# Hybrid layer: dilated attention, state-space branch, GLU, output projection, gated embedding

A Trainium2 kernel in Tile, and a series of changes to it. Each change is traced through the code, then its result is given.

The kernel splits the fp32 operands of its projections into a high and a low part, and `mm3` accumulates three products per tile in PSUM, first for the `w_in` projections. A state-space branch runs chunk kernels, `tensor_tensor_scan` and a Gelu, and spills its result to DRAM. Attention is the generator `attention()`, which `step` advances between the matmul groups of the value, `glu` and first output projection loops. Most weights pass through tags `wr`, `wh` and `wl`, later split operands through the 24 `pg` pages, and matmul results through four PSUM bank tags with 8 banks in all. The framework records every read and write, issues the semaphore waits, and gives a tile its slot when the earlier holder's last reader is done.

## The inputs

The reference program's inputs, by name, type and shape:

~~~text
x: float32 [1, 1024, 1024]
p: float32 [1, 1, 1024, 256]
mix_norm: float32 [1, 1024]
w_in: float32 [1, 1024, 3072]
q_norm: float32 [1, 64]
k_norm: float32 [1, 64]
lambda_re: float32 [1, 32, 64]
lambda_im: float32 [1, 32, 64]
log_dt: float32 [1, 32]
b_re: float32 [1, 32, 64, 16]
b_im: float32 [1, 32, 64, 16]
c_re: float32 [1, 32, 16, 64]
c_im: float32 [1, 32, 16, 64]
d_skip: float32 [1, 512]
w_glu: float32 [1, 512, 512]
b_glu: float32 [1, 512]
w_out: float32 [1, 1024, 1024]
ple_norm: float32 [1, 1024]
w_ple_gate: float32 [1, 1024, 1024]
w_ple_proj: float32 [1, 256, 1024]
~~~

## The kernel

This version passes the check below.

~~~python
import math
from contextlib import ExitStack
import numpy as np
import concourse.bass as bass
import concourse.tile as tile
from concourse import mybir
from concourse._compat import with_exitstack
F32 = mybir.dt.float32
F32R = mybir.dt.float32r
F16 = mybir.dt.float16
I32 = mybir.dt.int32
AF = mybir.ActivationFunctionType
OP = mybir.AluOpType
AX = mybir.AxisListType
BANKS = {"big": 2, "s": 3, "t": 2, "pv": 1}
PSUM = bass.MemoryType.PSUM
DRAM = bass.MemoryType.DRAM
AHEAD = 3000
RAW = (3, 2)
LE = "QQQQQQQQ"
ATT = 400
GS = 1
OS = (3,) * 16
ORDER = {"s": [(f, n) for n in range(2) for f in range(4)], "a": [(f, n) for f in range(4) for n in range(2)]}
PB = {"prb": (2, 2), "hl": (2, 2), "pt": (3, 2)}
SB = (2, 1, 1, 1, 4, 4, 4, 6)
P = 128
S = 1024
D = 1024
KT = 8
NB = 8
H = 8
G = 32
EPS = 1e-6
MAGIC = 12582912.0
PIO2 = (1.5703125, 4.837512969970703125e-4, 7.54978995489188216e-8)
LN2 = (0.693359375, -2.12194440e-4)
EXPC = (1.9875691500e-4, 1.3981999507e-3, 8.3334519073e-3, 4.1665795894e-2, 1.6666665459e-1, 5.0000001201e-1)
SINC = (-1.9515295891e-4, 8.3321608736e-3, -1.6666654611e-1)
COSC = (2.443315711809948e-5, -1.388731625493765e-3, 4.166664568298827e-2)
@with_exitstack
def hybrid_layer(ctx: ExitStack, tc: tile.TileContext, a: dict, dbg=None):
    nc = tc.nc
    V, A, Q, T = nc.vector, nc.scalar, nc.gpsimd, nc.tensor
    cp = ctx.enter_context(tc.tile_pool(name="cp", bufs=1))
    ps = ctx.enter_context(tc.tile_pool(name="ps", bufs=2, space=PSUM))
    dr = ctx.enter_context(tc.tile_pool(name="dr", bufs=1, space=DRAM))
    def bank(tag, name, shape=(P, 512)):
        return ps.tile(list(shape), F32, tag=tag, name=name, bufs=BANKS[tag])
    def const(name, shape, src):
        t = cp.tile(list(shape), F32, name=name)
        nc.sync.dma_start(t, src)
        return t
    def bcast_rows(ap, n):
        return ap.unsqueeze(0).to_broadcast([P, n])
    u_s = dr.tile([4, 8, P, P], F32, name="u_s")
    k_s = dr.tile([512, 240], F32, name="k_s")
    sg_s = dr.tile([512, S], F32, name="sg_s")
    sa_s = dr.tile([512, S], F32, name="sa_s")
    yg_s = dr.tile([512, S], F32, name="yg_s")
    h_s = dr.tile([D, S], F32, name="h_s")
    def mm3(o, lh, ll, rh, rl, first, last):
        T.matmul(o, lh, rh, start=first, stop=False)
        T.matmul(o, lh, rl, start=False, stop=False)
        T.matmul(o, ll, rh, start=False, stop=last)
    def rsqrt(pool, v, shape, tag):
        y = pool.tile(list(shape), I32, tag=tag + "y", name=tag + "y")
        t = pool.tile(list(shape), F32, tag=tag + "t", name=tag + "t")
        V.tensor_scalar(y, v.bitcast(I32), 1, None, op0=OP.logical_shift_right)
        V.tensor_scalar(y, y, -1.0, float(0x5F3759DF), op0=OP.mult, op1=OP.add)
        f = y.bitcast(F32)
        for _ in range(3):
            V.tensor_tensor(t, f, f, op=OP.mult)
            V.scalar_tensor_tensor(t, t, -0.5, v, op0=OP.mult, op1=OP.mult)
            V.scalar_tensor_tensor(f, t, 1.5, f, op0=OP.add, op1=OP.mult)
        return f
    ident = cp.tile([P, P], F32, name="ident")
    wp = ctx.enter_context(tc.tile_pool(name="wp", bufs=4, side="right"))
    rp = ctx.enter_context(tc.tile_pool(name="rp", bufs=2, side="right"))
    ph1 = ExitStack()
    rawp = [ph1.enter_context(tc.tile_pool(name="raw1", bufs=RAW[0], side="right"))]
    xp = ph1.enter_context(tc.tile_pool(name="xp", bufs=1, side="right"))
    mixn = xp.tile([P, KT], F32, name="mixn")
    nc.sync.dma_start(mixn, a["mix_norm"])
    sp = ExitStack()
    s1 = sp.enter_context(tc.tile_pool(name="s1", bufs=1))
    wbp = sp.enter_context(tc.tile_pool(name="wbp", bufs=2))
    def load_w(pool, src, k, c0, tagp="w", gain=None, nbuf=8, norm=None):
        with tc.high_priority(offset=AHEAD):
            return load_w_(pool, src, k, c0, tagp, gain, nbuf, norm)
    def load_w_(pool, src, k, c0, tagp, gain, nbuf, norm):
        raw = rawp[0].tile([P, 512], F32, tag="wr", name=f"{tagp}r{k}_{c0}")
        nc.sync.dma_start(raw, src[k * P:(k + 1) * P, c0:c0 + 512])
        hi = pool.tile([P, 512], F32R, tag=tagp + "h", name=f"{tagp}h{k}_{c0}", bufs=nbuf)
        lo = pool.tile([P, 512], F32R, tag=tagp + "l", name=f"{tagp}l{k}_{c0}", bufs=nbuf)
        if norm is not None:
            A.activation(ev(f"fro{k}"), raw, AF.Square, scale=mixn[:, k:k + 1], accum_out=norm)
        if gain is None:
            A.activation(hi, raw, AF.Copy)
            (V if k % 2 else Q).tensor_tensor(lo, raw, hi.bitcast(F32), op=OP.subtract)
        else:
            A.activation(hi, raw, AF.Copy, scale=gain)
            V.scalar_tensor_tensor(lo, raw, gain, hi.bitcast(F32), op0=OP.mult, op1=OP.subtract)
        return hi, lo
    xh = [xp.tile([P, S], F32R, name=f"xh{k}") for k in range(KT)]
    xl = [xp.tile([P, S], F32R, name=f"xl{k}") for k in range(KT)]
    rrp = ExitStack()
    rr = rrp.enter_context(tc.tile_pool(name="rr", bufs=1, side="right"))
    rrow = rr.tile([P, S], F32, name="rrow")
    xrp = ExitStack()
    xq = xrp.enter_context(tc.tile_pool(name="xq", bufs=1, side="right"))
    ss = [xq.tile([P, S], F32, name=f"ss{j}") for j in range(2)]
    col = cp.tile([P, 3 * NB], F32, name="col")
    rcol, rsq_, vcol = col[:, 0:NB], col[:, NB:2 * NB], col[:, 2 * NB:3 * NB]
    ones = cp.tile([P, 1], F32, name="ones")
    V.memset(ones, 1.0)
    def stats(parts, name, out_col, out_row):
        t = bank("t", name + "c", (P, NB))
        for b in range(NB):
            for j, s_ in enumerate(parts):
                T.matmul(t[:, b:b + 1], s_[:, b * P:(b + 1) * P], ones,
                         start=j == 0, stop=j == len(parts) - 1)
        V.tensor_scalar(vcol, t, 1.0 / D, EPS, op0=OP.mult, op1=OP.add)
        r = rsqrt(cp, vcol, [P, NB], "rs")
        V.tensor_copy(out_col, r)
        for n in range(2):
            m = bank("t", f"{name}r{n}")
            for b in range(4):
                T.matmul(m[:, b * P:(b + 1) * P], out_col[:, 4 * n + b:4 * n + b + 1].to_broadcast([P, P]),
                         ident, start=True, stop=True)
            V.tensor_copy(out_row[:, n * 512:(n + 1) * 512], m)
    wu = []
    acc = [bank(("big", "big", "s", "s", "s", "pv")[j], f"u{j}") for j in range(6)]
    for k in range(KT):
        xr = xq.tile([P, S], F32, tag="xr", name=f"xr{k}", bufs=4)
        A.dma_start(xr, a["x"][k * P:(k + 1) * P, :])
        wu.append(load_w(wp, a["w_in"], k, 2048))
        if k == 0:
            nc.sync.dma_start(ident, a["ident"])
        for n in range(2):
            c = slice(n * 512, (n + 1) * 512)
            A.activation(xh[k][:, c], xr[:, c], AF.Copy, scale=mixn[:, k:k + 1])
            V.scalar_tensor_tensor(xl[k][:, c], xr[:, c], mixn[:, k:k + 1], xh[k].bitcast(F32)[:, c],
                                   op0=OP.mult, op1=OP.subtract)
        for j in range(6):
            f, n = divmod(j, 2)
            c = slice(n * 512, (n + 1) * 512)
            mm3(acc[j], wu[k][0][:, f * P:(f + 1) * P], wu[k][1][:, f * P:(f + 1) * P],
                xh[k][:, c], xl[k][:, c], k == 0, k == KT - 1)
        if k < 2:
            A.activation(ss[k], xr, AF.Square)
        else:
            A.activation(xr, xr, AF.Square)
            (Q if k % 2 else V).tensor_tensor(ss[k % 2], ss[k % 2], xr, op=OP.add)
    with tc.high_priority(offset=AHEAD):
        stats(ss, "st1", rcol, rrow)
        V.tensor_tensor(rsq_, rcol, rcol, op=OP.mult)
    xrp.close()
    def p16(name):
        return s1.tile([P, G, 16], F32, tag="p16", name=name, bufs=7)
    def par(name, shape, src):
        t = p16(name) if len(shape) == 3 else s1.tile(list(shape), F32, name=name)
        for hf in range(2):
            nc.sync.dma_start(t[hf * 64:(hf + 1) * 64], src)
        return t
    lre = par("lre", [P, G], a["lambda_re"])
    lim = par("lim", [P, G], a["lambda_im"])
    ldt = s1.tile([P, G], F32, name="ldt")
    nc.sync.dma_start(ldt, bcast_rows(a["log_dt"], G))
    bre = par("bre", [P, G, 16], a["b_re"])
    bim = par("bim", [P, G, 16], a["b_im"])
    cre = par("cre", [P, G, 16], a["c_re"])
    cim = par("cim", [P, G, 16], a["c_im"])
    dsk = s1.tile([P, 4], F32, name="dsk")
    nc.sync.dma_start(dsk, a["d_skip"])
    eye16 = s1.tile([P, 16], F32, name="eye16")
    nc.sync.dma_start(eye16, a["eye16"])
    sgn = s1.tile([P, 1], F32, name="sgn")
    V.memset(sgn[0:64], 1.0)
    V.memset(sgn[64:128], -1.0)
    cnt = [0]
    def tmp(shape=(P, G), dt=F32, tag=None, bufs=12):
        cnt[0] += 1
        return s1.tile(list(shape), dt, tag=tag or "tmp", name=f"tmp{cnt[0]}", bufs=bufs)
    def named(n, shape=(P, G)):
        return s1.tile(list(shape), F32, name=n)
    def tt(o, x, y, op):
        V.tensor_tensor(o, x, y, op=op)
        return o
    def ts(o, x, s, op, s2_=None, op2=None):
        if op2 is None:
            V.tensor_scalar(o, x, s, None, op0=op)
        else:
            V.tensor_scalar(o, x, s, s2_, op0=op, op1=op2)
        return o
    def stt(o, x, s, y, op, op2):
        V.scalar_tensor_tensor(o, x, s, y, op0=op, op1=op2)
        return o
    def exp_exact(o, x):
        live = ts(tmp(), x, -87.3, OP.is_ge)
        xc = ts(tmp(), x, -87.3, OP.max, 88.0, OP.min)
        kf = ts(tmp(), xc, 1.4426950408889634, OP.mult, MAGIC, OP.add)
        ts(kf, kf, MAGIC, OP.subtract)
        r = stt(tmp(), kf, -LN2[0], xc, OP.mult, OP.add)
        stt(r, kf, -LN2[1], r, OP.mult, OP.add)
        q = ts(tmp(), r, EXPC[0], OP.mult)
        for c in EXPC[1:]:
            stt(q, q, c, r, OP.add, OP.mult)
        stt(q, q, 1.0, r, OP.add, OP.mult)
        ts(q, q, 1.0, OP.add)
        ki = tmp((P, G), I32, tag="tmpi", bufs=2)
        ts(ki, kf, 127.0, OP.add)
        ts(ki, ki, 23, OP.logical_shift_left)
        tt(q, q, ki.bitcast(F32), OP.mult)
        tt(o, q, live, OP.mult)
        return o
    dt = exp_exact(named("dt"), ldt)
    mag = exp_exact(named("mag"), tt(tmp(), lre, dt, OP.mult))
    th = tt(tmp(), lim, dt, OP.mult)
    kf = ts(tmp(), th, 2.0 / math.pi, OP.mult, MAGIC, OP.add)
    ts(kf, kf, MAGIC, OP.subtract)
    r = stt(tmp(), kf, -PIO2[0], th, OP.mult, OP.add)
    stt(r, kf, -PIO2[1], r, OP.mult, OP.add)
    stt(r, kf, -PIO2[2], r, OP.mult, OP.add)
    z = tt(tmp(), r, r, OP.mult)
    sn = ts(tmp(), z, SINC[0], OP.mult, SINC[1], OP.add)
    tt(sn, sn, z, OP.mult)
    stt(sn, sn, SINC[2], z, OP.add, OP.mult)
    stt(sn, sn, 1.0, r, OP.add, OP.mult)
    cs = ts(tmp(), z, COSC[0], OP.mult, COSC[1], OP.add)
    tt(cs, cs, z, OP.mult)
    stt(cs, cs, COSC[2], z, OP.add, OP.mult)
    stt(cs, cs, -0.5, z, OP.add, OP.mult)
    ts(cs, cs, 1.0, OP.add)
    fl = ts(tmp(), kf, 0.25, OP.mult, -0.375, OP.add)
    ts(fl, fl, MAGIC, OP.add)
    ts(fl, fl, MAGIC, OP.subtract)
    qd = stt(tmp(), fl, -4.0, kf, OP.mult, OP.add)
    hh = ts(tmp(), qd, 2.0, OP.is_ge)
    od = stt(qd, hh, -2.0, qd, OP.mult, OP.add)
    ev = ts(tmp(), od, -1.0, OP.mult, 1.0, OP.add)
    ts(hh, hh, -2.0, OP.mult, 1.0, OP.add)
    so = ts(tmp(), od, -2.0, OP.mult, 1.0, OP.add)
    tt(so, so, hh, OP.mult)
    snr, csr = named("snr"), named("csr")
    t1 = tt(tmp(), cs, od, OP.mult)
    tt(snr, sn, ev, OP.mult)
    tt(snr, snr, t1, OP.add)
    tt(snr, snr, hh, OP.mult)
    tt(t1, sn, od, OP.mult)
    tt(csr, cs, ev, OP.mult)
    tt(csr, csr, t1, OP.add)
    tt(csr, csr, so, OP.mult)
    are, aim = named("are"), named("aim")
    tt(are, mag, csr, OP.mult)
    tt(aim, mag, snr, OP.mult)
    den = tt(tmp(), lre, lre, OP.mult)
    t1 = tt(tmp(), lim, lim, OP.mult)
    tt(den, den, t1, OP.add)
    V.reciprocal(den, den)
    nre = ts(tmp(), are, -1.0, OP.add)
    scr, sci = named("scr"), named("sci")
    tt(scr, nre, lre, OP.mult)
    tt(t1, aim, lim, OP.mult)
    tt(scr, scr, t1, OP.add)
    tt(scr, scr, den, OP.mult)
    ts(scr, scr, sgn, OP.mult)
    tt(sci, aim, lre, OP.mult)
    tt(t1, nre, lim, OP.mult)
    tt(sci, sci, t1, OP.subtract)
    tt(sci, sci, den, OP.mult)
    ts(sci, sci, sgn, OP.mult)
    def bc(x, n):
        return x.unsqueeze(2).to_broadcast([P, G, n])
    ba, bb = p16("ba"), p16("bb")
    w16 = p16("w16")
    Q.tensor_tensor(ba, bre, bc(scr, 16), op=OP.mult)
    tt(w16, bim, bc(sci, 16), OP.mult)
    tt(ba, ba, w16, OP.subtract)
    Q.tensor_tensor(bb, bim, bc(scr, 16), op=OP.mult)
    tt(w16, bre, bc(sci, 16), OP.mult)
    tt(bb, bb, w16, OP.add)
    pa, pb = named("pa", (P, G, 9)), named("pb", (P, G, 9))
    for hf, (x0, y0) in enumerate(((1.0, 0.0), (0.0, -1.0))):
        hs = slice(hf * 64, hf * 64 + 64)
        V.memset(pa[hs, :, 0], x0)
        V.memset(pb[hs, :, 0], y0)
    V.tensor_copy(pa[0:64, :, 1], are[0:64])
    ts(pa[64:128, :, 1], aim[64:128], -1.0, OP.mult)
    ts(pb[0:64, :, 1], aim[0:64], -1.0, OP.mult)
    ts(pb[64:128, :, 1], are[64:128], -1.0, OP.mult)
    def csq(ore, oim, xre, xim, norm=False):
        t = tt(tmp(), xim, xim, OP.mult)
        t2 = tt(tmp(), xre, xre, OP.mult)
        t3 = tt(tmp(), xre, xim, OP.mult)
        tt(ore, t2, t, OP.subtract)
        ts(oim, t3, 2.0, OP.mult)
        if norm:
            t = tt(tmp(), ore, ore, OP.mult)
            t2 = tt(tmp(), oim, oim, OP.mult)
            tt(t, t, t2, OP.add)
            ts(t, t, -0.5, OP.mult, 1.5, OP.add)
            tt(ore, ore, t, OP.mult)
            tt(oim, oim, t, OP.mult)
        return ore, oim
    mre, mim = are, aim
    for m in (1, 2, 4):
        if m > 1:
            mre, mim = csq(named(f"are{m}"), named(f"aim{m}"), mre, mim)
        xa, xb = pa[:, :, 1:m + 1], pb[:, :, 1:m + 1]
        ya, yb = pa[:, :, m + 1:2 * m + 1], pb[:, :, m + 1:2 * m + 1]
        w = tmp((P, G, 4), tag="pw", bufs=2)[:, :, 0:m]
        tt(ya, xa, bc(mre, m), OP.mult)
        tt(w, xb, bc(mim, m), OP.mult)
        tt(ya, ya, w, OP.add)
        tt(yb, xb, bc(mre, m), OP.mult)
        w = tmp((P, G, 4), tag="pw", bufs=2)[:, :, 0:m]
        tt(w, xa, bc(mim, m), OP.mult)
        tt(yb, yb, w, OP.subtract)
    r8 = named("r8")
    tt(r8, mag, mag, OP.mult)
    tt(r8, r8, r8, OP.mult)
    tt(r8, r8, r8, OP.mult)
    e1c, e1s = csr, snr
    for j in range(3):
        e1c, e1s = csq(named(f"ec{j}"), named(f"es{j}"), e1c, e1s, norm=True)
    ebc, ebs = p16("ebc"), p16("ebs")
    eac, eas = named("eac", (P, G, 8)), named("eas", (P, G, 8))
    def table(tc_, ts_, n, c1, s1_):
        V.memset(tc_[:, :, 0], 1.0)
        V.memset(ts_[:, :, 0], 0.0)
        m, c, s = 1, c1, s1_
        while m < n:
            w = w16[:, :, 0:m]
            oc, os_ = tc_[:, :, m:2 * m], ts_[:, :, m:2 * m]
            ss_ = ts(tmp(), s, sgn, OP.mult)
            tt(oc, tc_[:, :, 0:m], bc(c, m), OP.mult)
            tt(w, ts_[:, :, 0:m], bc(ss_, m), OP.mult)
            tt(oc, oc, w, OP.subtract)
            tt(os_, ts_[:, :, 0:m], bc(c, m), OP.mult)
            tt(w, tc_[:, :, 0:m], bc(ss_, m), OP.mult)
            tt(os_, os_, w, OP.add)
            c, s = csq(tmp(tag="sq", bufs=4), tmp(tag="sq", bufs=4), c, s, norm=True)
            m *= 2
        return c, s
    c16, s16 = table(ebc, ebs, 16, e1c, e1s)
    e16c, e16s = named("e16c"), named("e16s")
    V.tensor_copy(e16c, c16)
    V.tensor_copy(e16s, s16)
    table(eac, eas, 8, e16c, e16s)
    def feat_tile(w, f, n, tag, name):
        o = bank(tag, name)
        c = slice(n * 512, (n + 1) * 512)
        for k in range(KT):
            mm3(o, w[k][0][:, f * P:(f + 1) * P], w[k][1][:, f * P:(f + 1) * P],
                xh[k][:, c], xl[k][:, c], k == 0, k == KT - 1)
        return o
    def ev(name, shape=(P, 512)):
        return rp.tile(list(shape), F32, tag="ev", name=name, bufs=4)
    def wa(name, shape, dt=F32):
        return rp.tile(list(shape), dt, tag="wa", name=name, bufs=2)
    def wb(name, shape, dt=F32):
        return wbp.tile(list(shape), dt, tag="wb", name=name, bufs=2)
    for f in range(4):
        ust = [ev(f"ust{f}{e}", (P, 4, P)) for e in range(2)]
        for n in range(2):
            o = acc[2 * f + n] if f < 3 else feat_tile(wu, f, n, "big", f"u{f}{n}")
            v5 = "p (b c e h) -> p e c b h"
            ov, rv = (t_.rearrange(v5, b=4, c=4, e=2) for t_ in (o, rrow[:, n * 512:(n + 1) * 512]))
            for e in range(2):
              with tc.high_priority(offset=AHEAD):
                V.tensor_tensor(ust[e][:, :, n * 64:(n + 1) * 64].rearrange("p c (b h) -> p c b h", b=4),
                                ov[:, e], rv[:, e], op=OP.mult)
        for e in range(2):
            nc.sync.dma_start(u_s[f, 4 * e:4 * e + 4].rearrange("j p k -> p j k"), ust[e])
    s2 = sp.enter_context(tc.tile_pool(name="s2", bufs=2))
    kz = s1.tile([P, 240], F32, name="kz")
    bm = [s1.tile([P, 4, 64], F32, name=f"bm{j}") for j in range(2)]
    Q.memset(kz, 0.0)
    for j in range(2):
        Q.memset(bm[j], 0.0)
    def q4(name, shape=(P, 4, P), tag="tt", bufs=SB[7]):
        return s2.tile(list(shape), F32, tag=tag, name=name, bufs=bufs)
    def over_l(x, n):
        return x.unsqueeze(3).to_broadcast([P, 4, n, 16])
    def over_c(x, n):
        return x.unsqueeze(2).to_broadcast([P, 4, n, 16])
    def ssm_kernels(f):
        wt = s2.tile([P, 8, P], F32, tag="wt", name=f"wt{f}", bufs=SB[1])
        fr = slice(f * P, (f + 1) * P)
        gts, cps = [], []
        kp = bank("pv", f"kp{f}")
        for h2 in range(2):
            gs = slice(8 * f + 4 * h2, 8 * f + 4 * h2 + 4)
            nm = f"_{f}{h2}"
            g = q4("g" + nm, (P, 4, 8, 16), "g", SB[2])
            w = q4("gw" + nm, (P, 4, 9, 16), "cw", SB[3])
            Q.tensor_tensor(g, over_l(pa[:, gs, 0:8], 8), over_c(ba[:, gs], 8), op=OP.mult)
            tt(w[:, :, 0:8], over_l(pb[:, gs, 0:8], 8), over_c(bb[:, gs], 8), OP.mult)
            tt(g, g, w[:, :, 0:8], OP.add)
            cpw = q4("cp" + nm, (P, 4, 9, 16), "cp", SB[4])
            w = q4("cw" + nm, (P, 4, 9, 16), "cw", SB[3])
            Q.tensor_tensor(cpw, over_l(pa[:, gs], 9), over_c(cre[:, gs], 9), op=OP.mult)
            tt(w, over_l(pb[:, gs], 9), over_c(cim[:, gs], 9), OP.mult)
            tt(cpw, cpw, w, OP.add)
            cps.append(cpw)
            for j in range(4):
                A.activation(bm[h2][:, j, 16 * j:16 * j + 16], g[:, j, 0, :], AF.Copy)
            for j in range(4):
                T.matmul(kp[64 * h2:64 * h2 + 64, 0:P], bm[h2][:, j, :],
                         cpw[:, j, 0:8, :].rearrange("p l c -> p (l c)"), start=j == 0, stop=j == 3)
            gp = bank("t", "gp" + nm)
            for j in range(4):
                T.transpose(gp[:, j * P:(j + 1) * P], g[:, j].rearrange("p l c -> p (l c)"), ident)
            gt = q4("gt" + nm, (P, 4, P), "gt", SB[5])
            A.activation(gt, gp.rearrange("p (g s) -> p g s", g=4), AF.Copy)
            gts.append(gt)
        stt(kz[:, 112:128], eye16, dsk[:, f:f + 1], kp[:, 0:16], OP.mult, OP.add)
        A.activation(kz[:, 128:240], kp[:, 16:P], AF.Copy)
        nc.sync.dma_start(k_s[fr], kz)
        for jr in range(8):
            nc.sync.dma_start(wt[16 * jr:16 * jr + 16],
                              k_s[fr, 16 * jr:16 * jr + P].rearrange("(g c) f -> c g f", c=16))
        return gts, cps, wt
    def ssm_inputs(f):
        ut = s2.tile([P, 8, P], F32, tag="ut", name=f"ut{f}", bufs=SB[0])
        nc.sync.dma_start(ut.rearrange("p g k -> p (g k)"), u_s[f].rearrange("j (c g) k -> (j c) (g k)", g=8))
        return ut
    def ssm_scan(f, h2, gts, cps, ut):
        g0 = 8 * f + 4 * h2
        gs = slice(g0, g0 + 4)
        nm = f"_{f}{h2}"
        gt, uth = gts[h2], ut[:, 4 * h2:4 * h2 + 4]
        ec, es = q4("ec" + nm, tag="e", bufs=SB[6]), q4("es" + nm, tag="e", bufs=SB[6])
        def hi_(x):
            return x[:, gs].unsqueeze(3).to_broadcast([P, 4, 8, 16])
        def lo_(x):
            return x[:, gs].unsqueeze(2).to_broadcast([P, 4, 8, 16])
        def v4(x):
            return x.rearrange("p g (a b) -> p g a b", b=16)
        w = q4("ew" + nm)
        Q.tensor_tensor(v4(ec), hi_(eac), lo_(ebc), op=OP.mult)
        tt(v4(w), hi_(eas), lo_(ebs), OP.mult)
        tt(ec, ec, w, OP.subtract)
        w = q4("ex" + nm)
        Q.tensor_tensor(v4(es), hi_(eas), lo_(ebc), op=OP.mult)
        tt(v4(w), hi_(eac), lo_(ebs), OP.mult)
        tt(es, es, w, OP.add)
        vp = bank("s", "vp" + nm)
        for j in range(4):
            T.matmul(vp[:, j * P:(j + 1) * P], gt[:, j, :], uth[:, j, :], start=True, stop=True)
        vp3 = vp.rearrange("p (g k) -> p g k", g=4)
        vs = q4("vs" + nm)
        A.activation(vs[0:64], vp3[64:128], AF.Copy)
        A.activation(vs[64:128], vp3[0:64], AF.Copy)
        w = q4("w" + nm)
        tt(w, vp3, ec, OP.mult)
        Q.tensor_tensor(vs, vs, es, op=OP.mult)
        tt(w, w, vs, OP.add)
        y = q4("y" + nm)
        for j in range(4):
            V.tensor_tensor_scan(y[:, j, :], r8[:, g0 + j:g0 + j + 1].to_broadcast([P, P]), w[:, j, :], 0.0,
                                 op0=OP.mult, op1=OP.add)
        ysw = q4("ysw" + nm)
        A.activation(ysw[0:64], y[64:128], AF.Copy)
        A.activation(ysw[64:128], y[0:64], AF.Copy)
        xpv = q4("xpv" + nm)
        V.memset(xpv[:, :, 0], 0.0)
        n = P - 1
        tt(xpv[:, :, 1:], y[:, :, 0:n], ec[:, :, 0:n], OP.mult)
        Q.tensor_tensor(ysw, ysw, es, op=OP.mult)
        tt(xpv[:, :, 1:], xpv[:, :, 1:], ysw[:, :, 0:n], OP.subtract)
        return xpv
    def ssm_out(f, h2, xpv, ygt, cps, ut, wt):
        cpw, nm = cps[h2], f"_{f}{h2}"
        uth, wth = ut[:, 4 * h2:4 * h2 + 4], wt[:, 4 * h2:4 * h2 + 4]
        yp = bank("s", "yp" + nm)
        for j in range(4):
            o = yp[:, j * P:(j + 1) * P]
            T.matmul(o, uth[:, j, :], wth[:, j, :], start=True, stop=False)
            T.matmul(o, xpv[:, j, :], cpw[:, j, 1:9, :].rearrange("p l c -> p (l c)"), start=False, stop=True)
        for e in range(2):
            A.activation(ygt[e][:, :, 4 * h2:4 * h2 + 4, :].rearrange("p i g c -> p g i c"),
                         yp.rearrange("p (g i c) -> p g i c", g=4, i=8)[:, :, 4 * e:4 * e + 4], AF.Gelu)
    def ssm_store(f, ygt):
        fr = slice(f * P, (f + 1) * P)
        for e in range(2):
            yt = bank("t", f"yt{f}{e}")
            for c in range(4):
                T.transpose(yt[:, c * P:(c + 1) * P],
                            ygt[1 - e][:, 3 - c].rearrange("p g c -> p (g c)"), ident)
            yo = wb(f"yo{f}{e}", (P, 8, 4, 16))
            A.activation(yo.rearrange("p b c h -> p c b h"),
                         yt.rearrange("p (c b h) -> p c b h", c=4, b=8), AF.Copy)
            nc.sync.dma_start(
                yg_s[fr].rearrange("p (b c e h) -> p b c e h", b=8, c=4, e=2)[:, :, :, e, :], yo)
    ker, inp, xpv, ygt = {0: ssm_kernels(0)}, {0: ssm_inputs(0)}, {}, {}
    for i in range(9):
        f, h2 = divmod(i, 2)
        if i < 8:
            xpv[i] = ssm_scan(f, h2, *ker[f][:2], inp[f])
            if not h2 and f < 3:
                ker[f + 1], inp[f + 1] = ssm_kernels(f + 1), ssm_inputs(f + 1)
        if i:
            f, h2 = divmod(i - 1, 2)
            if not h2:
                ygt[f] = [wa(f"ygt{f}{e}", (P, 4, 8, 16)) for e in range(2)]
            ssm_out(f, h2, xpv[i - 1], ygt[f], ker[f][1], inp[f], ker[f][2])
            if h2:
                ssm_store(f, ygt[f])
    sp.close()
    for c0, dst in ((2560, sg_s), (1536, sa_s)):
        w = [load_w(wp, a["w_in"], k, c0) for k in range(KT)]
        for f in range(4):
            for n in range(2):
                o = feat_tile(w, f, n, "big", f"g{c0}{f}{n}")
                gt_ = ev(f"gate{c0}{f}{n}")
                with tc.high_priority(offset=AHEAD):
                    V.tensor_tensor(gt_, o, rrow[:, n * 512:(n + 1) * 512], op=OP.mult)
                    A.activation(gt_, gt_, AF.Silu)
                nc.sync.dma_start(dst[f * P:(f + 1) * P, n * 512:(n + 1) * 512], gt_)
    rrp.close()
    kvp = ExitStack()
    vpool = kvp.enter_context(tc.tile_pool(name="vpool", bufs=1))
    def tok_tile(w, b, name):
        o = bank("big", name)
        for k in range(KT):
            c = slice(b * P, (b + 1) * P)
            mm3(o, xh[k][:, c], xl[k][:, c], w[k][0], w[k][1], k == 0, k == KT - 1)
        return o
    at = kvp.enter_context(tc.tile_pool(name="at", bufs=1))
    ph2 = ExitStack()
    b2 = ph2.enter_context(tc.tile_pool(name="b2", bufs=2))
    b3, turn = [], {}
    def b2t(tag, name, shape, bufs, dt=F32):
        return b2.tile(list(shape), dt, tag=tag, name=name, bufs=bufs)
    def buf(tag, name, shape, dt=F32):
        turn[tag] = turn.get(tag, 0) + 1
        i = b3 and turn[tag] % sum(PB[tag]) >= PB[tag][0]
        return b3[0].tile(list(shape), dt, tag=tag, name=name, bufs=PB[tag][1]) if i else \
            b2t(tag, name, shape, PB[tag][0], dt)
    def halves(name):
        return buf("hl", name, (P, 10, P), F16)
    qh, ql, ks = (at.tile([P, H, S], F16, name=n) for n in ("qh", "ql", "ks"))
    gv = b2t("prb", "gv", (P, 64), PB["prb"][0])
    vc = at.tile([P, 4, H, 2, 64], F16, name="vc")
    gq, gk = ev("gq", (P, 64)), ev("gk", (P, 64))
    nc.sync.dma_start(gq, bcast_rows(a["q_norm"], 64))
    nc.sync.dma_start(gk, bcast_rows(a["k_norm"], 64))
    gc = cp.tile([P, 4], F32, name="gc")
    gm, lm, igm = gc[:, 0:1], gc[:, 1:2], gc[:, 2:3]
    stt(gv, gq, -0.125, gk, OP.mult, OP.mult)
    V.tensor_reduce(gm, gv, axis=AX.X, op=OP.max)
    V.tensor_reduce(lm, gv, axis=AX.X, op=OP.min)
    stt(gm, lm, -1.0, gm, OP.mult, OP.max)
    ts(gm, gm, 1.0, OP.max)
    V.reciprocal(igm, gm)
    ts(gv, gv, igm, OP.mult)
    mask = const("mask", [P, 4 * P + 7 * 32], a["mask"])
    ts(mask, mask, igm, OP.mult, -1.0, OP.mult)
    def per_head(x):
        return x.unsqueeze(2).to_broadcast([P, 8, 64])
    for which, c0 in (("q", 0), ("k", 512)):
        w = [load_w(wp, a["w_in"], k, c0) for k in range(KT)]
        for bp in range(4):
            ms = rp.tile([P, 2, 8], F32, tag="ms", name=f"ms{which}{bp}")
            raws = []
            for b in (2 * bp, 2 * bp + 1):
                o = tok_tile(w, b, f"{which}{b}").rearrange("p (h d) -> p h d", d=64)
                raw, sq = ev(f"raw{which}{b}", (P, 8, 64)), wa(f"sq{which}{b}", (P, 8, 64))
                with tc.high_priority(offset=100):
                    A.activation(sq, o, AF.Square)
                    if which == "q":
                        V.tensor_tensor(raw, o, gv.unsqueeze(1).to_broadcast([P, 8, 64]), op=OP.mult)
                    else:
                        A.activation(raw, o, AF.Copy)
                V.tensor_reduce(ms[:, b % 2], sq, axis=AX.X, op=OP.add)
                raws.append(raw)
            bs = slice(2 * bp, 2 * bp + 2)
            tt(ms, ms, rsq_[:, bs].unsqueeze(2).to_broadcast([P, 2, 8]), OP.mult)
            ts(ms, ms, 1.0 / 64, OP.mult, EPS, OP.add)
            rs = rsqrt(rp, ms, [P, 2, 8], "qs")
            tt(rs, rs, rcol[:, bs].unsqueeze(2).to_broadcast([P, 2, 8]), OP.mult)
            for b in (2 * bp, 2 * bp + 1):
                raw, c = raws[b % 2], slice(b * P, (b + 1) * P)
                Q.tensor_tensor(raw, raw, per_head(rs[:, b % 2]), op=OP.mult)
                if which == "q":
                    both = raw.unsqueeze(2).to_broadcast([P, 8, 2, 64])
                    hi, lo = (halves(f"{which}{n}{b}")[:, 0:8] for n in "hl")
                    hv, lv = (t_.rearrange("p h (u d) -> p h u d", u=2) for t_ in (hi, lo))
                    A.activation(hv, both, AF.Copy)
                    tt(lv, both, hv, OP.subtract)
                    nc.sync.dma_start(qh[:, :, c], hi, transpose=True)
                    nc.sync.dma_start(ql[:, :, c], lo, transpose=True)
                else:
                    hl = halves(f"{which}{b}")[:, 0:8]
                    A.activation(hl[:, :, 0:64], raw, AF.Copy)
                    tt(hl[:, :, 64:128], raw, hl[:, :, 0:64], OP.subtract)
                    nc.sync.dma_start(ks[:, :, c], hl, transpose=True)
    mix = {}
    def split(hi, lo, src):
        A.activation(hi, src, AF.Copy)
        Q.tensor_tensor(lo, src, hi.bitcast(F32), op=OP.subtract)
    def mdense(b, n):
        return mask[:, (3 - b) * P:(3 - b + n) * P]
    def mfar(b):
        return mask[:, 4 * P + (7 - b) * 32:4 * P + (7 - b) * 32 + P]
    dense_kb = {0: (0, 1), 1: (0, 2), 2: (0, 3), 3: (0, 4), 4: (3, 5), 5: (4, 6), 6: (4, 7), 7: (4, 8)}
    def attention():
        for pr in range(4):
            atok = [wa(f"atok{pr}{n}", (P, 4, P)) for n in range(2)]
            for hd in (2 * pr, 2 * pr + 1):
                qh_, ql_, ks_ = qh[:, hd], ql[:, hd], ks[:, hd]
                st = b2t("st", f"st{hd}", (P, 24), 2)
                mx, mf, dn = (st[:, 8 * j:8 * j + 8] for j in range(3))
                pv = bank("pv", f"pv{hd}").rearrange("p (b d) -> p b d", d=64)
                first = True
                def row_min(b, out, sc, msk, init, acc_):
                    V.tensor_tensor_reduce(out, sc, msk, gm, init, op0=OP.add, op1=OP.min, accum_out=acc_[:, b:b + 1])
                for half in range(2):
                    bs = range(4 * half, 4 * half + 4)
                    nf = half
                    prb, parts, flip = {}, {}, {}
                    for b in bs:
                        k0, k1 = dense_kb[b]
                        prb[b] = buf("prb", f"p{hd}{b}", (P, 5, P))
                    if half:
                        far = bank("s", f"far{hd}")
                        for b in bs:
                            for qq, st_ in ((qh_, True), (ql_, False)):
                                for c in range(4):
                                    T.matmul(far[32 * c:32 * c + 32, (b - 4) * P:(b - 3) * P],
                                             qq[:, b * P + 32 * c:b * P + 32 * c + 32],
                                             ks_[:, 0:512].rearrange("p (b q) -> p b q", q=P)[:, :, 32 * c:32 * c + 32],
                                             start=st_, stop=not st_, tile_position=(0, 32 * c))
                        for b in bs:
                            row_min(b, prb[b][:, 0], far[:, (b - 4) * P:(b - 3) * P], mfar(b), 3.3e38, mf)
                    for b in bs:
                        k0, k1 = dense_kb[b]
                        n = k1 - k0
                        nt = n + nf
                        sc = bank("s", f"sc{hd}{b}")
                        T.matmul(sc[:, 0:n * P], qh_[:, b * P:(b + 1) * P], ks_[:, k0 * P:k1 * P], start=True, stop=False)
                        T.matmul(sc[:, 0:n * P], ql_[:, b * P:(b + 1) * P], ks_[:, k0 * P:k1 * P], start=False, stop=True)
                        bc_ = slice(b, b + 1)
                        row_min(b, prb[b][:, nf:nt].rearrange("p a b -> p (a b)"), sc[:, 0:n * P], mdense(n - 1, n),
                                mf[:, bc_] if half else 3.3e38, mx)
                        pb_ = prb[b][:, 0:nt]
                        A.activation(pb_, pb_, AF.Exp, bias=mx[:, bc_], scale=-1.0, accum_out=dn[:, bc_])
                        hl = halves(f"hl{hd}{b}")
                        V.tensor_copy(hl[:, 0:nt], pb_)
                        (Q if LE[b] == "Q" else V).tensor_tensor(hl[:, nt:2 * nt], pb_, hl[:, 0:nt], op=OP.subtract)
                        pt = buf("pt", f"pt{hd}{b}", (P, 10, P), F16)
                        nc.sync.dma_start(pt[:, 0:2 * nt], hl[:, 0:2 * nt], transpose=True)
                        for j in range(n):
                            for lp, lv in ((0, 0), (0, 1), (1, 0)):
                                T.matmul(pv[:, b, :], pt[:, j + nf + nt * lp, :], vv[:, k0 + j, hd, lv, :], start=first,
                                         stop=False)
                                first = False
                        if half:
                            for lp, lv in ((0, 0), (0, 1), (1, 0)):
                                for c in range(4):
                                    T.matmul(pv[32 * c:32 * c + 32, b, :], pt[:, nt * lp, 32 * c:32 * c + 32],
                                             vc[:, c, hd, lv, :], start=False, stop=b == 7 and lp == 1,
                                             tile_position=(0, 32 * c))
                        if b < 7:
                            yield
                V.reciprocal(dn, dn)
                ts(dn, dn, isv, OP.mult)
                for n in range(2):
                    bsl = slice(4 * n, 4 * n + 4)
                    tt(atok[n][:, :, 64 * (hd % 2):64 * (hd % 2) + 64], pv[:, bsl],
                       dn[:, bsl].unsqueeze(2).to_broadcast([P, 4, 64]), OP.mult)
                if hd % 2 == 0:
                    yield
            for n in range(2):
                c = slice(n * 512, (n + 1) * 512)
                gl = ev(f"ga{pr}{n}")
                nc.sync.dma_start(gl, sa_s[pr * P:(pr + 1) * P, c])
                tp = bank("t", f"at{pr}{n}")
                for j in range(4):
                    T.transpose(tp[:, j * P:(j + 1) * P], atok[n][:, j], ident)
                tt(gl, tp, gl, OP.mult)
                mix[pr, n] = page(f"mah{pr}{n}"), page(f"mal{pr}{n}")
                split(*mix[pr, n], gl)
            yield
    att = attention()
    def step(n):
        for _ in range(n):
            with tc.high_priority(offset=ATT):
                next(att, None)
    vv = vpool.tile([P, NB, H, 2, 64], F16, name="vv")
    sc_ = cp.tile([P, 12 + NB], F32, name="vscale")
    fro, sv, isv, rv = sc_[:, 0:8], sc_[:, 8:9], sc_[:, 9:10], sc_[:, 12:12 + NB]
    w = [load_w(wp, a["w_in"], k, 1024, norm=fro[:, k:k + 1]) for k in range(KT)]
    with tc.high_priority(offset=AHEAD):
        V.tensor_reduce(sc_[:, 10:11], fro, axis=AX.X, op=OP.add)
        fp = bank("t", "fp", (P, 1))
        T.matmul(fp, ones.to_broadcast([P, P]), sc_[:, 10:11], start=True, stop=True)
        V.tensor_copy(sc_[:, 11:12], fp)
        sr = rsqrt(cp, sc_[:, 11:12], [P, 1], "rs")
        ts(sv, sr, 1024.0, OP.mult)
        V.reciprocal(isv, sv)
        ts(rv, rcol, sv, OP.mult)
    for b in range(NB):
        if b == 4:
            for kb in range(4):
                for c in range(4):
                    nc.sync.dma_start(vc[32 * kb:32 * kb + 32, c], vv[32 * c:32 * c + 32, kb])
        o = tok_tile(w, b, f"v{b}")
        with tc.high_priority(offset=AHEAD):
            o3 = o.rearrange("p (h d) -> p h d", d=64)
            A.activation(vv[:, b, :, 0, :], o3, AF.Copy, scale=rv[:, b:b + 1])
            stt(vv[:, b, :, 1, :], o3, rv[:, b:b + 1], vv[:, b, :, 0, :], OP.mult, OP.subtract)
        step(1)
    ph1.close()
    rawp[0] = ctx.enter_context(tc.tile_pool(name="raw2", bufs=RAW[1], side="right"))
    mp = ctx.enter_context(tc.tile_pool(name="mp", bufs=24, side="right"))
    b3.append(ph2.enter_context(tc.tile_pool(name="b3", bufs=2, side="right")))
    def page(name, dt=F32R):
        return mp.tile([P, 512], dt, tag="pg", name=name, bufs=24)
    def ld(name):
        return ev(name)
    bg = cp.tile([P, 4], F32, name="bg")
    nc.sync.dma_start(bg, a["b_glu"])
    ts(bg, bg, 0.5, OP.mult)
    w = [load_w(wp, a["w_glu"], k, 0) for k in range(4)]
    for n in range(2):
        c = slice(n * 512, (n + 1) * 512)
        yg = []
        for k in range(4):
            yg.append((page(f"ygh{k}{n}"), page(f"ygl{k}{n}")))
            y = ld(f"yl{k}{n}")
            nc.sync.dma_start(y, yg_s[k * P:(k + 1) * P, c])
            split(*yg[k], y)
        for f in range(4):
            mix[4 + f, n] = page(f"msh{f}{n}"), page(f"msl{f}{n}")
            o = bank("big", f"glu{f}{n}")
            for k in range(4):
                mm3(o, w[k][0][:, f * P:(f + 1) * P], w[k][1][:, f * P:(f + 1) * P], *yg[k], k == 0, k == 3)
            y = ld(f"ym{f}{n}")
            nc.sync.dma_start(y, yg_s[f * P:(f + 1) * P, c])
            gl = ld(f"gm{f}{n}")
            nc.sync.dma_start(gl, sg_s[f * P:(f + 1) * P, c])
            Q.tensor_tensor(y, y, gl, op=OP.mult)
            A.activation(gl, o, AF.Tanh, bias=bg[:, f:f + 1], scale=0.5)
            stt(y, gl, 1.0, y, OP.add, OP.mult)
            split(*mix[4 + f, n], y)
            step(GS)
    def out_proj(part, ks4, src, scale, done):
        for sec in range(2):
            w = {k: load_w(wp, a["w_out"], k, sec * 512) for k in ks4}
            for fi, n in ORDER[part]:
                f, c = sec * 4 + fi, slice(n * 512, (n + 1) * 512)
                xr = ev(f"xo{part}{f}{n}")
                nc.sync.dma_start(xr, src[f * P:(f + 1) * P, c])
                o = bank("big", f"o{part}{f}{n}")
                for k in ks4:
                    mm3(o, w[k][0][:, fi * P:(fi + 1) * P], w[k][1][:, fi * P:(fi + 1) * P],
                        *mix[k, n], k == ks4[0], k == ks4[-1])
                stt(xr, o, scale, xr, OP.mult, OP.add)
                done(f, n, c, xr)
                if part == "s":
                    step(OS[sec * 8 + n * 4 + fi])
    def spill(f, n, c, xr):
        nc.sync.dma_start(h_s[f * P:(f + 1) * P, c], xr)
    out_proj("s", (4, 5, 6, 7), a["x"], 0.5, spill)
    step(64)
    ph2.close()
    kvp.close()
    hp = ctx.enter_context(tc.tile_pool(name="hp", bufs=1))
    ss = [hp.tile([P, S], F32, name=f"ss{j}b") for j in range(2)]
    plen = hp.tile([P, KT], F32, name="plen")
    nc.sync.dma_start(plen, a["ple_norm"])
    hh_ = [hp.tile([P, S], F32R, name=f"hh{k}") for k in range(KT)]
    hl_ = [hp.tile([P, S], F32R, name=f"hl{k}") for k in range(KT)]
    def finish(f, n, c, xr):
        A.activation(hh_[f][:, c], xr, AF.Copy)
        tt(hl_[f][:, c], xr, hh_[f].bitcast(F32)[:, c], OP.subtract)
        if f < 2:
            A.activation(ss[f][:, c], xr, AF.Square)
        else:
            A.activation(xr, xr, AF.Square)
            Q.tensor_tensor(ss[f % 2][:, c], ss[f % 2][:, c], xr, op=OP.add)
    out_proj("a", (0, 1, 2, 3), h_s, 1.0, finish)
    rrow = hp.tile([P, S], F32, name="rrow2")
    stats(ss, "st2", rcol, rrow)
    pp = {}
    for k in range(2):
        for n in range(2):
            pp[k, n] = page(f"ph{k}{n}"), page(f"pl{k}{n}")
            pr_ = ld(f"pr{k}{n}")
            nc.sync.dma_start(pr_, a["p"][k * P:(k + 1) * P, n * 512:(n + 1) * 512])
            split(*pp[k, n], pr_)
    for sec in range(2):
        w = [load_w(wp, a["w_ple_gate"], k, sec * 512, gain=plen[:, k:k + 1]) for k in range(KT)]
        wq = [load_w(hp, a["w_ple_proj"], k, sec * 512, "q", nbuf=2) for k in range(2)]
        for fi in range(4):
            f = sec * 4 + fi
            fs = slice(fi * P, (fi + 1) * P)
            for n in range(2):
                c = slice(n * 512, (n + 1) * 512)
                o = bank("big", f"gt{f}{n}")
                for k in range(KT):
                    mm3(o, w[k][0][:, fs], w[k][1][:, fs], hh_[k][:, c], hl_[k][:, c], k == 0, k == KT - 1)
                e = bank("s", f"pe{f}{n}")
                for k in range(2):
                    mm3(e, wq[k][0][:, fs], wq[k][1][:, fs], *pp[k, n], k == 0, k == 1)
                gt_ = ld(f"gg{f}{n}")
                tt(gt_, o, rrow[:, c], OP.mult)
                A.activation(gt_, gt_, AF.Sigmoid)
                tt(gt_, e, gt_, OP.mult)
                Q.tensor_tensor(gt_, gt_, hl_[f].bitcast(F32)[:, c], op=OP.add)
                tt(gt_, gt_, hh_[f].bitcast(F32)[:, c], OP.add)
                nc.sync.dma_start(a["out"][f * P:(f + 1) * P, c], gt_)
def _tokens(x):
    f = x.shape[1]
    y = np.asarray(x).reshape(8, 16, 2, 4, f)[:, :, ::-1, ::-1, :]
    return np.ascontiguousarray(y.transpose(4, 0, 3, 2, 1).reshape(f, S))
def _untokens(y):
    f = y.shape[0]
    x = np.asarray(y).reshape(f, 8, 4, 2, 16).transpose(1, 4, 3, 2, 0)[:, :, ::-1, ::-1, :]
    return np.ascontiguousarray(x.reshape(S, f))
def _w_in_columns():
    n = np.arange(3072)
    n[2048:2560] = n[2048:2560].reshape(4, 8, 16).transpose(0, 2, 1).reshape(512)
    return n
def _mask():
    pos = np.arange(P)
    c, e, h = 3 - pos // 32, 1 - (pos % 32) // 16, pos % 16
    off = 8 * h + 4 * e + c
    neg = np.float32(-3e38)
    def lnn(dl):
        n = ((dl >= 0) & (dl <= 128)).astype(int) + ((dl >= 0) & (dl % 4 == 0) & (dl <= 512)) \
            + ((dl >= 0) & (dl % 16 == 0) & (dl <= 2048))
        return np.where(n > 0, np.log(np.maximum(n, 1)), neg).astype(np.float32)
    m = np.zeros((P, 4 * P + 7 * 32), np.float32)
    for i, d in enumerate((3, 2, 1, 0)):
        m[:, i * P:(i + 1) * P] = lnn(off[:, None] + 128 * d - off[None, :])
    s = np.arange(32)
    e2, h2 = 1 - s // 16, s % 16
    for i, d in enumerate((7, 6, 5, 4, 3, 2, 1)):
        k = (8 * h2 + 4 * e2)[None, :] + c[:, None]
        m[:, 4 * P + i * 32:4 * P + (i + 1) * 32] = neg if d == 1 else lnn(off[:, None] + 128 * d - k)
    return m
def _layout(inputs):
    i = {k: np.asarray(v) for k, v in inputs.items()}
    c = np.ascontiguousarray
    def cols(v):
        return c(v.reshape(-1, P).T)
    return {
        "x": _tokens(i["x"][0]),
        "p": _tokens(i["p"][0, 0]),
        "mix_norm": cols(i["mix_norm"][0]),
        "ple_norm": cols(i["ple_norm"][0]),
        "b_glu": cols(i["b_glu"][0]),
        "w_in": c(i["w_in"][0][:, _w_in_columns()]),
        "w_glu": c(i["w_glu"][0]),
        "w_out": c(i["w_out"][0]),
        "w_ple_gate": c(i["w_ple_gate"][0]),
        "w_ple_proj": c(i["w_ple_proj"][0]),
        "q_norm": c(i["q_norm"][0]),
        "k_norm": c(i["k_norm"][0]),
        "lambda_re": c(i["lambda_re"][0].T),
        "lambda_im": c(i["lambda_im"][0].T),
        "log_dt": c(i["log_dt"][0]),
        "b_re": c(i["b_re"][0].transpose(1, 0, 2)),
        "b_im": c(i["b_im"][0].transpose(1, 0, 2)),
        "c_re": c(i["c_re"][0].transpose(2, 0, 1)),
        "c_im": c(i["c_im"][0].transpose(2, 0, 1)),
        "d_skip": c(i["d_skip"][0].reshape(4, P).T),
        "ident": np.eye(P, dtype=np.float32),
        "eye16": c(np.tile(np.eye(16, dtype=np.float32), (8, 1))),
        "mask": _mask(),
    }
def kernel(**inputs):
    import concourse.bacc as bacc
    from concourse.bass_utils import run_bass_kernel_spmd
    nc = bacc.Bacc("TRN2", target_bir_lowering=False, num_devices=1)
    arrays, aps = {}, {}
    for name, v in _layout(inputs).items():
        arrays[f"in_{name}"] = v
        aps[name] = nc.dram_tensor(f"in_{name}", v.shape, mybir.dt.from_np(v.dtype), kind="ExternalInput").ap()
    aps["out"] = nc.dram_tensor("out_t", (D, S), F32, kind="ExternalOutput").ap()
    with tile.TileContext(nc, schedule_with_timeline_sim=True) as tc:
        hybrid_layer(tc, aps)
    r = run_bass_kernel_spmd(nc, [arrays], core_ids=[0])
    return _untokens(r.results[0]["out_t"])[None]
~~~

## The check

Each version is built for the chip and then run in the instruction-level simulator with its race detector on. The run must end, and the outputs must be finite and agree with the reference within bounds. A version can fail by a data race (a PSUM bank conflict among them), a semaphore race, a deadlock, NaN or inf, wrong values, a read of memory that it has not written, or a refusal by the build. The simulator fills memory that was never written with NaN and refuses most reads of bytes that still belong to an earlier tile. Tile gives a tile its slot at its first write; tiles of one tag take their slots in the order in which the code first writes them, while other ready work may be reordered; a deadlock over slots is found when the kernel is built.

## Change 1, to the kernel above

~~~diff
--- before.py
+++ after.py
@@ -17,10 +17,9 @@
 DRAM = bass.MemoryType.DRAM
 AHEAD = 3000
 RAW = (3, 2)
-LE = "QQQQQQQQ"
-ATT = 400
+ATT = 0
 GS = 1
-OS = (3,) * 16
+OS = (2,) * 12 + (6,) * 4
 ORDER = {"s": [(f, n) for n in range(2) for f in range(4)], "a": [(f, n) for f in range(4) for n in range(2)]}
 PB = {"prb": (2, 2), "hl": (2, 2), "pt": (3, 2)}
 SB = (2, 1, 1, 1, 4, 4, 4, 6)
@@ -606,6 +605,8 @@
     def mfar(b):
         return mask[:, 4 * P + (7 - b) * 32:4 * P + (7 - b) * 32 + P]
     dense_kb = {0: (0, 1), 1: (0, 2), 2: (0, 3), 3: (0, 4), 4: (3, 5), 5: (4, 6), 6: (4, 7), 7: (4, 8)}
+    HE = V
+    LE = (Q, Q, Q, Q, Q, Q, Q, Q)
     def attention():
         for pr in range(4):
             atok = [wa(f"atok{pr}{n}", (P, 4, P)) for n in range(2)]
@@ -648,8 +649,8 @@
                         pb_ = prb[b][:, 0:nt]
                         A.activation(pb_, pb_, AF.Exp, bias=mx[:, bc_], scale=-1.0, accum_out=dn[:, bc_])
                         hl = halves(f"hl{hd}{b}")
-                        V.tensor_copy(hl[:, 0:nt], pb_)
-                        (Q if LE[b] == "Q" else V).tensor_tensor(hl[:, nt:2 * nt], pb_, hl[:, 0:nt], op=OP.subtract)
+                        HE.tensor_copy(hl[:, 0:nt], pb_)
+                        LE[b].tensor_tensor(hl[:, nt:2 * nt], pb_, hl[:, 0:nt], op=OP.subtract)
                         pt = buf("pt", f"pt{hd}{b}", (P, 10, P), F16)
                         nc.sync.dma_start(pt[:, 0:2 * nt], hl[:, 0:2 * nt], transpose=True)
                         for j in range(n):
@@ -735,6 +736,7 @@
             split(*yg[k], y)
         for f in range(4):
             mix[4 + f, n] = page(f"msh{f}{n}"), page(f"msl{f}{n}")
+            step(GS)
             o = bank("big", f"glu{f}{n}")
             for k in range(4):
                 mm3(o, w[k][0][:, f * P:(f + 1) * P], w[k][1][:, f * P:(f + 1) * P], *yg[k], k == 0, k == 3)
@@ -746,7 +748,6 @@
             A.activation(gl, o, AF.Tanh, bias=bg[:, f:f + 1], scale=0.5)
             stt(y, gl, 1.0, y, OP.add, OP.mult)
             split(*mix[4 + f, n], y)
-            step(GS)
     def out_proj(part, ks4, src, scale, done):
         for sec in range(2):
             w = {k: load_w(wp, a["w_out"], k, sec * 512) for k in ks4}
~~~

The change sets `ATT` to 0, redistributes the `OS` counts, replaces the `LE` string with a local engine table `LE` and the `V` of the `tensor_copy` with a local `HE`, and moves `step(GS)` ahead of each `glu` matmul group. Two things are to be checked: whether `mah` and `mal` pages first written ahead of the last `glu` group can get `pg` slots without circular waiting, and whether the new `OS` counts keep later pages within 24 slots.

`attention()` yields 16 times per `pr`. The `NB` loop takes 8 steps, so the last `glu` step, at `f` = 3 and `n` = 1, is the sixteenth and writes `mah00`, `mal00`, `mah01`, `mal01`, now ahead of `glu31`. At that point the `msh`/`msl` pages of `n` = 0 hold 8 slots, `yg` of `n` = 1 holds 8, and `msh`/`msl` of `f` = 0 to 2 hold 6: 22 of 24. The first pair takes the last two. The second pair waits for `yg` pages, last read by the `mm3` calls into `glu31`. Those calls need weights, `yg` and a `big` bank emptied by an earlier `Tanh`, and no later page. Eight slots come free, and `msh31`, `msl31` follow.

`OS` sums to 24 + 24 = 48, and 8 + 8 + 48 = 64 yields. Step 32 falls on index 7: 16 `msh`/`msl` pages plus 8 make 24. Steps 48 and 64 fall on indices 13 and 15. Index 11 ends the reads of the 8 `n` = 0 pages, and `pr` 2 and 3 take those 8.

Verdict: it passes the check.

Result: the version passed the check.

## Change 2, to the kernel above

This one passes the check and is taken as given; a later change starts from it.

~~~diff
--- before.py
+++ after.py
@@ -16,10 +16,18 @@
 PSUM = bass.MemoryType.PSUM
 DRAM = bass.MemoryType.DRAM
 AHEAD = 3000
+XA = 1
 RAW = (3, 2)
 LE = "QQQQQQQQ"
+HE = "VVVVVVVV"
+EY = "QQQQ"
+EM = "QQQQ"
+EG = "QQQQ"
+EA = "QQ"
 ATT = 400
 GS = 1
+QB = ("big", "s", "big", "s")
+VG = ((0, 1), (2,), (3,), (4,), (5,), (6,), (7,))
 OS = (3,) * 16
 ORDER = {"s": [(f, n) for n in range(2) for f in range(4)], "a": [(f, n) for f in range(4) for n in range(2)]}
 PB = {"prb": (2, 2), "hl": (2, 2), "pt": (3, 2)}
@@ -81,7 +89,8 @@
     rawp = [ph1.enter_context(tc.tile_pool(name="raw1", bufs=RAW[0], side="right"))]
     xp = ph1.enter_context(tc.tile_pool(name="xp", bufs=1, side="right"))
     mixn = xp.tile([P, KT], F32, name="mixn")
-    nc.sync.dma_start(mixn, a["mix_norm"])
+    with tc.high_priority(offset=AHEAD):
+        nc.sync.dma_start(mixn, a["mix_norm"])
     sp = ExitStack()
     s1 = sp.enter_context(tc.tile_pool(name="s1", bufs=1))
     wbp = sp.enter_context(tc.tile_pool(name="wbp", bufs=2))
~~~

## Change 3, on top of change 2

~~~diff
--- before.py
+++ after.py
@@ -26,8 +26,6 @@
 EA = "QQ"
 ATT = 400
 GS = 1
-QB = ("big", "s", "big", "s")
-VG = ((0, 1), (2,), (3,), (4,), (5,), (6,), (7,))
 OS = (3,) * 16
 ORDER = {"s": [(f, n) for n in range(2) for f in range(4)], "a": [(f, n) for f in range(4) for n in range(2)]}
 PB = {"prb": (2, 2), "hl": (2, 2), "pt": (3, 2)}
@@ -118,7 +116,7 @@
     rrow = rr.tile([P, S], F32, name="rrow")
     xrp = ExitStack()
     xq = xrp.enter_context(tc.tile_pool(name="xq", bufs=1, side="right"))
-    ss = [xq.tile([P, S], F32, name=f"ss{j}") for j in range(2)]
+    ss = [xq.tile([P, S], F32, name="ss")]
     col = cp.tile([P, 3 * NB], F32, name="col")
     rcol, rsq_, vcol = col[:, 0:NB], col[:, NB:2 * NB], col[:, 2 * NB:3 * NB]
     ones = cp.tile([P, 1], F32, name="ones")
@@ -142,29 +140,43 @@
     acc = [bank(("big", "big", "s", "s", "s", "pv")[j], f"u{j}") for j in range(6)]
     for k in range(KT):
         xr = xq.tile([P, S], F32, tag="xr", name=f"xr{k}", bufs=4)
-        A.dma_start(xr, a["x"][k * P:(k + 1) * P, :])
+        with tc.high_priority(offset=AHEAD):
+            for c in (slice(0, 512), slice(512, S)) if k == 0 else (slice(0, S),):
+                A.dma_start(xr[:, c], a["x"][k * P:(k + 1) * P, c])
         wu.append(load_w(wp, a["w_in"], k, 2048))
         if k == 0:
             nc.sync.dma_start(ident, a["ident"])
         for n in range(2):
             c = slice(n * 512, (n + 1) * 512)
-            A.activation(xh[k][:, c], xr[:, c], AF.Copy, scale=mixn[:, k:k + 1])
-            V.scalar_tensor_tensor(xl[k][:, c], xr[:, c], mixn[:, k:k + 1], xh[k].bitcast(F32)[:, c],
-                                   op0=OP.mult, op1=OP.subtract)
+            with tc.high_priority(offset=AHEAD if k < XA else 0):
+                A.activation(xh[k][:, c], xr[:, c], AF.Copy, scale=mixn[:, k:k + 1])
+                V.scalar_tensor_tensor(xl[k][:, c], xr[:, c], mixn[:, k:k + 1], xh[k].bitcast(F32)[:, c],
+                                       op0=OP.mult, op1=OP.subtract)
         for j in range(6):
             f, n = divmod(j, 2)
             c = slice(n * 512, (n + 1) * 512)
             mm3(acc[j], wu[k][0][:, f * P:(f + 1) * P], wu[k][1][:, f * P:(f + 1) * P],
                 xh[k][:, c], xl[k][:, c], k == 0, k == KT - 1)
-        if k < 2:
-            A.activation(ss[k], xr, AF.Square)
+        if k == 0:
+            A.activation(ss[0], xr, AF.Square)
         else:
             A.activation(xr, xr, AF.Square)
-            (Q if k % 2 else V).tensor_tensor(ss[k % 2], ss[k % 2], xr, op=OP.add)
+            (Q if k % 2 else V).tensor_tensor(ss[0], ss[0], xr, op=OP.add)
+    uraw = [xq.tile([P, S], F32, tag="xr", name=f"uraw{f}", bufs=4) for f in range(4)]
+    with tc.high_priority(offset=AHEAD):
+        for j in range(6):
+            A.activation(uraw[j // 2][:, (j % 2) * 512:(j % 2 + 1) * 512], acc[j], AF.Copy)
+    acc = [bank("big", f"u{j}") for j in (6, 7)]
+    for k in range(KT):
+        for n in range(2):
+            mm3(acc[n], wu[k][0][:, 3 * P:], wu[k][1][:, 3 * P:], xh[k][:, n * 512:(n + 1) * 512],
+                xl[k][:, n * 512:(n + 1) * 512], k == 0, k == KT - 1)
+    with tc.high_priority(offset=AHEAD):
+        for n in range(2):
+            A.activation(uraw[3][:, n * 512:(n + 1) * 512], acc[n], AF.Copy)
     with tc.high_priority(offset=AHEAD):
         stats(ss, "st1", rcol, rrow)
         V.tensor_tensor(rsq_, rcol, rcol, op=OP.mult)
-    xrp.close()
     def p16(name):
         return s1.tile([P, G, 16], F32, tag="p16", name=name, bufs=7)
     def par(name, shape, src):
@@ -373,15 +385,16 @@
     for f in range(4):
         ust = [ev(f"ust{f}{e}", (P, 4, P)) for e in range(2)]
         for n in range(2):
-            o = acc[2 * f + n] if f < 3 else feat_tile(wu, f, n, "big", f"u{f}{n}")
+            o = uraw[f][:, n * 512:(n + 1) * 512]
             v5 = "p (b c e h) -> p e c b h"
             ov, rv = (t_.rearrange(v5, b=4, c=4, e=2) for t_ in (o, rrow[:, n * 512:(n + 1) * 512]))
             for e in range(2):
               with tc.high_priority(offset=AHEAD):
-                V.tensor_tensor(ust[e][:, :, n * 64:(n + 1) * 64].rearrange("p c (b h) -> p c b h", b=4),
+                (V if e else Q).tensor_tensor(ust[e][:, :, n * 64:(n + 1) * 64].rearrange("p c (b h) -> p c b h", b=4),
                                 ov[:, e], rv[:, e], op=OP.mult)
         for e in range(2):
             nc.sync.dma_start(u_s[f, 4 * e:4 * e + 4].rearrange("j p k -> p j k"), ust[e])
+    xrp.close()
     s2 = sp.enter_context(tc.tile_pool(name="s2", bufs=2))
     kz = s1.tile([P, 240], F32, name="kz")
     bm = [s1.tile([P, 4, 64], F32, name=f"bm{j}") for j in range(2)]
@@ -607,13 +620,14 @@
                     tt(hl[:, :, 64:128], raw, hl[:, :, 0:64], OP.subtract)
                     nc.sync.dma_start(ks[:, :, c], hl, transpose=True)
     mix = {}
-    def split(hi, lo, src):
+    def split(hi, lo, src, eng=Q):
         A.activation(hi, src, AF.Copy)
-        Q.tensor_tensor(lo, src, hi.bitcast(F32), op=OP.subtract)
+        eng.tensor_tensor(lo, src, hi.bitcast(F32), op=OP.subtract)
     def mdense(b, n):
         return mask[:, (3 - b) * P:(3 - b + n) * P]
     def mfar(b):
         return mask[:, 4 * P + (7 - b) * 32:4 * P + (7 - b) * 32 + P]
+    E = {"Q": Q, "V": V}
     dense_kb = {0: (0, 1), 1: (0, 2), 2: (0, 3), 3: (0, 4), 4: (3, 5), 5: (4, 6), 6: (4, 7), 7: (4, 8)}
     def attention():
         for pr in range(4):
@@ -741,7 +755,7 @@
             yg.append((page(f"ygh{k}{n}"), page(f"ygl{k}{n}")))
             y = ld(f"yl{k}{n}")
             nc.sync.dma_start(y, yg_s[k * P:(k + 1) * P, c])
-            split(*yg[k], y)
+            split(*yg[k], y, E[EY[k]])
         for f in range(4):
             mix[4 + f, n] = page(f"msh{f}{n}"), page(f"msl{f}{n}")
             o = bank("big", f"glu{f}{n}")
@@ -751,10 +765,10 @@
             nc.sync.dma_start(y, yg_s[f * P:(f + 1) * P, c])
             gl = ld(f"gm{f}{n}")
             nc.sync.dma_start(gl, sg_s[f * P:(f + 1) * P, c])
-            Q.tensor_tensor(y, y, gl, op=OP.mult)
+            E[EG[f]].tensor_tensor(y, y, gl, op=OP.mult)
             A.activation(gl, o, AF.Tanh, bias=bg[:, f:f + 1], scale=0.5)
             stt(y, gl, 1.0, y, OP.add, OP.mult)
-            split(*mix[4 + f, n], y)
+            split(*mix[4 + f, n], y, E[EM[f]])
             step(GS)
     def out_proj(part, ks4, src, scale, done):
         for sec in range(2):
~~~

The change evacuates the `u` accumulators into `uraw` tiles, keeps one `ss` sum, splits the `ust` products between `V` and `Q`, closes `xq` later, raises some priorities and adds engine tables for `split`. Two things are to be checked: whether `uraw` obtains its `xr` slots and stays live through every `ust` product, and whether `xq`, held open longer, fits in SBUF beside `s1`.

Tag `xr` has 4 slots, first written in the order `xr0` to `xr7`, then `uraw0` to `uraw3`. `xr4` to `xr7` are last read by the `Square` and the add into `ss[0]`, neither of which reads a `uraw`. After `k` = 7 six copies empty `u0` to `u5`. `u6` and `u7` take the two `big` banks that the copies of `u0` and `u1` free, and their `mm3` calls read only `wu`, `xh` and `xl`, so `uraw3` is filled last and no wait points back. `xrp.close()` now follows the `ust` loop, whose products read `uraw` and `rrow`. Both lie in SBUF, so `Q` may read them.

`xq` is 4 KiB for `ss` and 16 KiB for `xr`. With `wp` 32, `rp` 12.4, `raw1` 6, `xp` 64 and `rr` 4, the right side takes 138.4 KiB. `cp` 3.7, `s1` 27.6 and `wbp` 4 bring the total to 173.7 KiB, under the 208 KiB that are usable. `s2` still opens after the close. `E[EY[k]]`, `E[EG[f]]` and `E[EM[f]]` all give `Q`.

Verdict: it passes the check.

Result: the version passed the check.

## Change 4, to the kernel above

~~~diff
--- before.py
+++ after.py
@@ -369,10 +369,11 @@
             ov, rv = (t_.rearrange(v5, b=4, c=4, e=2) for t_ in (o, rrow[:, n * 512:(n + 1) * 512]))
             for e in range(2):
               with tc.high_priority(offset=AHEAD):
-                V.tensor_tensor(ust[e][:, :, n * 64:(n + 1) * 64].rearrange("p c (b h) -> p c b h", b=4),
+                (V if e else Q).tensor_tensor(ust[e][:, :, n * 64:(n + 1) * 64].rearrange("p c (b h) -> p c b h", b=4),
                                 ov[:, e], rv[:, e], op=OP.mult)
         for e in range(2):
             nc.sync.dma_start(u_s[f, 4 * e:4 * e + 4].rearrange("j p k -> p j k"), ust[e])
+    xrp.close()
     s2 = sp.enter_context(tc.tile_pool(name="s2", bufs=2))
     kz = s1.tile([P, 240], F32, name="kz")
     bm = [s1.tile([P, 4, 64], F32, name=f"bm{j}") for j in range(2)]
~~~

The change sends the `ust` products with `e` equal to 0 to `Q` in place of `V`, and adds an `xrp.close()` after the `ust` loop. Two things are to be checked: whether every operand of those `Q.tensor_tensor` calls, `ov` included, lies in memory that GpSimd can access, and whether `xrp.close()` at both places leaves the pool stack and all live tiles intact.

For `f` < 3 the source is `o = acc[2 * f + n]`. `acc` is built by `bank(...)`, which returns `ps.tile(...)`, and `ps` is opened with `space=PSUM`. `ov` is a `rearrange` of `o`, so it names the same PSUM bytes; `rv` is a view of `rrow` and `ust[e]` an `ev` tile, both in SBUF. `(V if e else Q)` gives `Q`, that is `nc.gpsimd`, for `e` = 0, in 8 of the 16 products. The Trainium skill, PSUM — Partial Sum Buffer, states that GpSimd has no PSUM access and that an operation with such an operand is refused. The first product, `f` = 0, `n` = 0, `e` = 0, reads `u0` on `Q`, and the build stops there. This is a limit of the chip itself.

The first `xrp.close()` stands behind `stats` and takes `xq` off the stack. The second finds the `ExitStack` empty and does nothing. The `ust` products use `o`, `rrow` and `ust`, which belong to `ps`, `rr` and `rp`, so no live tile is lost at that place.

Verdict: the build refuses it.

Result: the version was refused by the build.

~~~text
ValueError: I-893 (InstTensorTensor): ins[0], tensor 'u0_118', is in PSUM, which the Pool engine (nc.gpsimd) cannot read or write, and the compiler refuses it. Issue this instruction on nc.vector or nc.scalar, or give it a tensor in SBUF
  line 887, in kernel: hybrid_layer(tc, aps)
  line 372, in hybrid_layer: (V if e else Q).tensor_tensor(ust[e][:, :, n * 64:(n + 1) * 64].rearrange("p c (b h) -> p c b h", b=4),
~~~
